# A change to a kernel

A Trainium2 kernel in raw Bass. Each change is traced through the code before it is run; then its result is given, and at the end why.

## The inputs

From the reference program:

~~~python
D_MODEL = 1024
BATCH = 1
SEQ = 1024
DEPTH = 2
DEC_BATCH = 1
DEC_SEQ = 64
PAST_LEN = 256
CHUNK = 64
HEAD_DIM = 64
D_MIX = D_MODEL
RMS_EPS = 1e-6
NEG_INF = -1e30
N_EVEN = (DEPTH + 1) // 2
N_ODD = DEPTH // 2
H_A = (D_MIX // 2) // HEAD_DIM
KVH_A = 2
G_A = H_A // KVH_A
WINDOW = 128
A_LEFT = WINDOW // CHUNK
A_KEEP = min(WINDOW, PAST_LEN)
T5_BUCKETS = 32
T5_MAX_DIST = 128
C_B = D_MIX // 2
H_B = C_B // HEAD_DIM
DECAY_LORA = 64
ICLR_LORA = 64
VRES_LORA = 32
GATE_LORA = 128
LNX_EPS = 64e-5
B_SPLITS = (C_B, DECAY_LORA, C_B, C_B, ICLR_LORA, GATE_LORA)
B_PROJ = sum(B_SPLITS)
H_C = (D_MIX // 2) // HEAD_DIM
C_LEFT = 8
C_KEEP = min(C_LEFT * CHUNK, PAST_LEN)
REL_CLIP = 128
C_D = D_MIX // 2
CONV_W = 31
LN_EPS = 1e-5
D_FF = -(-8 * D_MODEL // (3 * 256)) * 256
E_SPLITS = (H_A * HEAD_DIM, KVH_A * HEAD_DIM, KVH_A * HEAD_DIM, B_PROJ)
O_SPLITS = (H_C * HEAD_DIM, H_C * HEAD_DIM, H_C * HEAD_DIM, 2 * C_D)
E_IN = sum(E_SPLITS)
O_IN = sum(O_SPLITS)
~~~

The reference program's inputs, by name, type and shape:

~~~text
x_prompt: float32 [1, 1024, 1024]
x_sample: float32 [1, 64, 1024]
cache_a_k: float32 [1, 1, 128, 2, 64]
cache_a_v: float32 [1, 1, 128, 2, 64]
state_b_wkv: float32 [1, 1, 8, 64, 64]
state_b_shift: float32 [1, 1, 1792]
cache_c_k: float32 [1, 1, 256, 8, 64]
cache_c_v: float32 [1, 1, 256, 8, 64]
state_d_conv: float32 [1, 1, 30, 512]
norm_mix_g: float32 [2, 1024]
norm_ffn_g: float32 [2, 1024]
norm_final_g: float32 [1024]
t5_table: float32 [32, 8]
w_in_e: float32 [1, 1024, 2560]
w_out_e: float32 [1, 1024, 1024]
a_sink: float32 [1, 8]
b_mu: float32 [1, 1792]
b_w0: float32 [1, 512]
b_w2: float32 [1, 64, 512]
b_a0: float32 [1, 512]
b_a2: float32 [1, 64, 512]
b_g2: float32 [1, 128, 512]
b_kk: float32 [1, 512]
b_ka: float32 [1, 512]
b_rk: float32 [1, 8, 64]
b_lnx_w: float32 [1, 512]
b_lnx_b: float32 [1, 512]
b_v0: float32 [0, 512]
b_v1: float32 [0, 512, 32]
b_v2: float32 [0, 32, 512]
w_in_o: float32 [1, 1024, 2560]
w_out_o: float32 [1, 1024, 1024]
c_rel_table: float32 [1, 8, 257]
d_dw_w: float32 [1, 31, 512]
d_dw_b: float32 [1, 512]
d_ln_g: float32 [1, 512]
d_ln_b: float32 [1, 512]
ffn_w_gate: float32 [2, 1024, 2816]
ffn_w_up: float32 [2, 1024, 2816]
ffn_w_down: float32 [2, 2816, 1024]
~~~

## The kernel

This version passes the check below. Parts that the changes do not touch are left out, as marked.

~~~python
from contextlib import ExitStack
import numpy as np
import concourse.bass as bass
from concourse import mybir
F32 = mybir.dt.float32
F32R = mybir.dt.float32r
ACT = mybir.ActivationFunctionType
ALU = mybir.AluOpType
AX = mybir.AxisListType.X
ds = bass.ds
P = 128
D = 1024
KT = D // P
SEQ = 1024
DEC = 64
NT = SEQ + DEC
CHUNK = 64
HD = 64
PAIRS = 4
GROUPS = [(0, 384), (384, 384), (768, 320)]
NG = len(GROUPS)
# ... lines 22 to 25 left out
NPB = 14
# ... lines 27 to 32 left out
LEVELS = 6
C_CACHE = 256
NEG = -1e30
RMS_EPS = 1e-6
LNX_EPS = 64e-5
# ... lines 38 to 44 stand in the diff
def repeat(eng, start, end, body):
    if end - start <= 1:
        for i in range(start, end):
            body(i)
    else:
        with eng.Fori(start, end) as i:
            body(i)
class Chain:
    def __init__(self, eng, sem):
        self.eng, self.sem, self.n, self.extra = eng, sem, 0, 0
    def step(self, ins):
        ins.then_inc(self.sem, 1)
        self.n += 1
        return self.n
    def wait(self, n):
        self.eng.wait_ge(self.sem, self.extra + n)
    def __call__(self, ins):
        self.wait(self.step(ins))
# ... lines 63 to 74 left out
def trunk(nc, d):
    ctx = ExitStack()
    with ctx:
# ... lines 78 to 83 left out
        TMP0 = H0 + 2 * KT * tok
# ... lines 85 to 89 left out
        h_hi = at("h_hi", [P, KT, NT], H0, F32R)
        h_lo = at("h_lo", [P, KT, NT], H0 + KT * tok, F32R)
        sumsq = at("sumsq", [P, NT], TMP0)
        rstd = at("rstd", [P, NT], TMP0 + tok)
        o = TMP0 + 2 * tok
        gate_t = at("gate_t", [P, NG, 384], o)
        up_t = at("up_t", [P, 2, 384], o + 4608)
        hid_t = at("hid_t", [P, 2, 384], o + 7680)
        shift_t = at("shift_t", [P, 2, W1], o)
        sq_t = gate_t
        x = at("x", [P, KT, NT], BIG0)
# ... lines 101 to 108 left out
        w_raw = [at(f"w_raw{s}", [P, KT, P], WR0 + s * 4 * D) for s in range(2)]
        w_hi = [at(f"w_hi{s}", [P, KT, P], WR0 + (2 + s) * 4 * D, F32R) for s in range(2)]
        w_lo = [at(f"w_lo{s}", [P, KT, P], WR0 + (4 + s) * 4 * D, F32R) for s in range(2)]
        cursor = [CO0]
        def whole(t):
            return t[tuple(slice(None) for _ in t.shape)]
# ... lines 115 to 118 left out
        ident = const("ident", [P, P])
        flip = const("flip", [P, P])
        ones = const("ones", [P, P])
        head_ones = const("head_ones", [P, P])
        sa_mask = const("sa_mask", [P, 4, P])
        level_mask = const("level_mask", [P, LEVELS - 1, P])
        gains = const("gains", [P, 5, KT])
        mu = const("mu", [P, NPB])
        shift_in = const("shift_in", [P, NPB])
        shift_out = const("shift_out", [P, 2, NPB])
        rw_par = const("rw_par", [P, PAIRS, 9])
        rc = const("rc", [P, 9])
        conv_par = const("conv_par", [P, 4, TAPS + 3])
        cc = const("cc", [P, TAPS + 3])
        sink = const("sink", [P, 8])
# ... lines 134 to 181 left out
        pick_a = const("pick_a", [P, VEC_A])
        pick_c = const("pick_c", [P, 3, VEC_C])
        table_a = const("table_a", [P, 8])
        table_c = const("table_c", [P, 3, 8])
        vec_sb = const("vec_sb", [P, 2, VEC_C])
# ... lines 187 to 193 stand in the diff
            rw_loaded squashed r_staged low_done sg_ready cum_ready exp_ready ksq_ready
            ss_done root_ready rk_ready bonus_done prep_ready hat_ready tm_done tm_ready ab_done sa_ready
            x_init bt_ready y_done ysb_ready xprod_done xadd akv_done akv_ready wz_done wz_ready reff_done
            r_ready mh_done mdiag_ready hbd_ready mbd_ready s_init s_done s_new yb_done y_stored mean_done
            yc_ready var_done vr_ready vroot_ready zg_done gated state_ready
# ... lines 199 to 201 left out
        sm = {n: sem(n) for n in names}
        w_loaded = [sm["w_loaded0"], sm["w_loaded1"]]
        x_loaded = [sem(f"x_loaded{g}") for g in range(NG)]
        stages = [("w_e", 20, KT, 0), ("w_oe", 8, KT, 0)]
        for k0, kn in FFN_GROUPS:
            stages += [("w_gu0", 2 * kn, KT, 2 * k0), ("w_d0", 8, kn, k0)]
        stages += [("w_o", 20, KT, 0), ("w_oo", 8, KT, 0)]
        for k0, kn in FFN_GROUPS:
            stages += [("w_gu1", 2 * kn, KT, 2 * k0), ("w_d1", 8, kn, k0)]
# ... lines 211 to 223 left out
        def pe_tile(pe, n, slot, kn, hi, lo, before=None):
            pe.wait_ge(sm["w_hi_ready"], n + 1)
            pe.wait_ge(sm["w_lo_ready"], n + 1)
            for g, (c0, cn) in enumerate(GROUPS):
                if not (isinstance(n, int) and n < 2):
                    pe.wait_ge(sm["evac_done"], n * NG + (g + 1 - 2 * NG))
                if before:
                    before(g)
                out = PS[:, NG * slot + g, 0:cn]
                for k in range(kn):
                    w_h, w_l = w_hi[slot][:, k, :], w_lo[slot][:, k, :]
                    a_h, a_l = hi[:, k, c0:c0 + cn], lo[:, k, c0:c0 + cn]
                    pe.matmul(out, w_h, a_h, start=k == 0, stop=False)
# ... lines 237 to 246 stand in the diff
            def pair(j):
                for slot in range(2):
                    pe_tile(pe, 2 * j + (base + slot), slot, kn, hi, lo)
            repeat(pe, 1, count // 2, pair)
        def pe_stats(pe, norm):
            for g, (c0, cn) in enumerate(GROUPS):
                n = norm * NG + g
# ... lines 254 to 261 stand in the diff
            return lambda g: pe.wait_ge(sm["h_lo_ready"], h * KT * NG + KT * (g + 1))
        def hidden_ready(pe, layer, k0, kn):
            return lambda g: pe.wait_ge(sm["hid_lo_ready"], NG * (layer * FT + k0 + kn - 1) + g + 1)
        def sp_tile(sp, s, slot, i):
            name, _, kn, first = stages[s]
            n = i + bases[s]
            if not (isinstance(n, int) and n < 2):
                sp.wait_ge(sm["w_lo_ready"], n - 1)
            src = d[name][i + first, :, :, :] if not name.startswith("w_d") else d[name][i, :, first:first + kn, :]
            sp.dma_start(w_raw[slot][:, 0:kn, :], src).then_inc(w_loaded[slot], 16)
        def sp_first(sp, s):
            if s < len(stages):
                sp_tile(sp, s, 0, 0)
                sp_tile(sp, s, 1, 1)
        def sp_rest(sp, s):
            def pair(j):
                for slot in range(2):
                    sp_tile(sp, s, slot, 2 * j + slot)
            repeat(sp, 1, stages[s][1] // 2, pair)
        def act_hi(act, j, slot, base, kn):
            act.wait_ge(w_loaded[slot], j * 16 + (base // 2 + 1) * 16)
            if not (isinstance(j, int) and base + 2 * j < 2):
                act.wait_ge(sm["product_done"], j * (2 * NG) + (base + slot - 1) * NG)
            act.activation(w_hi[slot][:, 0:kn, :], w_raw[slot][:, 0:kn, :], ACT.Copy).then_inc(sm["w_hi_ready"], 1)
        def act_stage(act, s, work=None):
            _, count, kn, _ = stages[s]
# ... lines 288 to 292 left out
            repeat(act, 0, count // 2 - 1, pair)
            for slot in range(2):
                if work:
                    work(count // 2 - 1, slot)
# ... lines 297 to 299 left out
        def pool_lo(pool, n, slot, kn):
            pool.wait_ge(sm["w_hi_ready"], n + 1)
            pool.tensor_tensor(w_lo[slot][:, 0:kn, :], w_raw[slot][:, 0:kn, :],
                               w_hi[slot][:, 0:kn, :].bitcast(F32), ALU.subtract).then_inc(sm["w_lo_ready"], 1)
        def pool_stage(pool, s, work=None):
            _, count, kn, _ = stages[s]
# ... lines 306 to 311 left out
            repeat(pool, 0, count // 2 - 1, pair)
            for slot in range(2):
                if work:
                    work(count // 2 - 1, slot)
# ... lines 316 to 320 left out
        def wait_x(eng, norm, i, g):
            if norm == 0:
                eng.wait_ge(x_loaded[g], 16)
            else:
                eng.wait_ge(sm["evac_done"], i * NG + (x_from[norm] * NG + g + 1))
        def act_h(act, norm, h, order):
            for i, g in order:
                c0, cn = GROUPS[g]
                wait_x(act, norm, i, g)
                act.activation(h_hi[:, ds(i, 1), c0:c0 + cn], x[:, ds(i, 1), c0:c0 + cn], ACT.Copy,
                               scale=gains[:, norm, ds(i, 1)]).then_inc(sm["h_hi_ready"], 1)
        def dve_h(dve, norm, h, order, first):
            for n, (i, g) in enumerate(order):
                c0, cn = GROUPS[g]
                dve.wait_ge(sm["h_hi_ready"], first + (n + 1))
                dve.scalar_tensor_tensor(h_lo[:, ds(i, 1), c0:c0 + cn], x[:, ds(i, 1), c0:c0 + cn],
                                         gains[:, norm, ds(i, 1)],
                                         h_hi[:, ds(i, 1), c0:c0 + cn].bitcast(F32),
                                         ALU.mult, ALU.subtract).then_inc(sm["h_lo_ready"], 1)
        by_group = [(i, g) for g in range(NG) for i in range(KT)]
        def pool_sq_start(pool, norm):
# ... lines 342 to 357 stand in the diff
                dve.wait_ge(sm["stat_done"], n + 1)
                dve.tensor_scalar(rstd[:, c0:c0 + cn], PS[:, 6 + n % 2, 0:cn], 1.0 / D, RMS_EPS,
                                  ALU.mult, ALU.add).then_inc(sm["stat_read"], 1)
                dve.wait_ge(sm["stat_read"], n + 1)
                dve.reciprocal(rstd[:, c0:c0 + cn], rstd[:, c0:c0 + cn]).then_inc(sm["ms_ready"], 1)
        def act_rstd(act, norm):
            for g, (c0, cn) in enumerate(GROUPS):
                act.wait_ge(sm["ms_ready"], norm * NG + g + 1)
                act.activation(rstd[:, c0:c0 + cn], rstd[:, c0:c0 + cn], ACT.Sqrt).then_inc(sm["rstd_ready"], 1)
        def dve_scaled(dve, n, slot, g, out, signal=True):
            c0, cn = GROUPS[g]
            dve.wait_ge(sm["product_done"], n * NG + (g + 1))
            ins = dve.tensor_tensor(out, PS[:, NG * slot + g, 0:cn], rstd[:, c0:c0 + cn], ALU.mult)
            if signal:
                ins.then_inc(sm["evac_done"], 1)
        PC = SEQ - GROUPS[-1][0]
        def dve_scaled_split(dve, n, slot, out_prompt, out_sample):
            c0, cn = GROUPS[-1]
            dve.wait_ge(sm["product_done"], n * NG + NG)
            dve.tensor_tensor(out_prompt, PS[:, NG * slot + NG - 1, 0:PC], rstd[:, c0:c0 + PC], ALU.mult)
            dve.tensor_tensor(out_sample, PS[:, NG * slot + NG - 1, PC:cn], rstd[:, c0 + PC:NT], ALU.mult)\
               .then_inc(sm["evac_done"], 1)
        def dve_first_rstd(dve, norm):
            dve.wait_ge(sm["rstd_ready"], (norm + 1) * NG)
        def dve_in_even(dve, chain):
# ... lines 383 to 385 left out
            def rwkv_tiles(j):
                for slot in range(2):
                    i = 2 * j + slot
                    for g in range(NG - 1):
                        c0, cn = GROUPS[g]
                        dve_scaled(dve, i + bases[0], slot, g, pb[:, ds(i, 1), 1 + c0:1 + c0 + cn])
                    c0 = GROUPS[-1][0]
# ... lines 393 to 395 left out
            dve.wait_ge(sm["evac_done"], NPB * NG)
            dve.memset(pb[:, :, 0:1], 0.0)
            chain(dve.tensor_copy(pb[:, :, 1 + SEQ:2 + SEQ], shift_in[:, :].unsqueeze(2)))
# ... lines 399 to 401 left out
            for i in range(6):
                for g, (c0, cn) in enumerate(GROUPS):
                    dve_scaled(dve, i + (bases[0] + NPB), i % 2, g, akvq[:, i, c0:c0 + cn])
                for t in range(NPB * i // 6, NPB * (i + 1) // 6):
                    if t >= 2:
                        chain.wait(shifted[t - 2])
                    chain(dve.tensor_tensor(shift_t[:, t % 2, :], pb[:, t, 0:W1], pb[:, t, 1:PBW], ALU.subtract))
                    ins = dve.scalar_tensor_tensor(pb[:, t, 1:PBW], shift_t[:, t % 2, :], mu[:, t:t + 1],
                                                   pb[:, t, 1:PBW], ALU.mult, ALU.add)
                    shifted.append(chain.step(ins))
            chain.wait(shifted[-1])
        def dve_in_odd(dve):
# ... lines 414 to 417 left out
            def attention_tiles(j):
                for slot in range(2):
                    i = 2 * j + slot
                    for g, (c0, cn) in enumerate(GROUPS):
                        dve_scaled(dve, i + bases[s], slot, g, cproj[:, ds(i, 1), c0:c0 + cn])
            repeat(dve, 0, 6, attention_tiles)
            def conv_tiles(j):
# ... lines 425 to 427 left out
                for g, (c0, cn) in enumerate(GROUPS):
                    dve_scaled(dve, n, 0, g, gate_t[:, g, 0:cn])
                for g, (c0, cn) in enumerate(GROUPS):
                    if g == 2:
                        dve.wait_ge(sm["u_ready"], j * NG + 1)
                    dve_scaled(dve, n + 1, 1, g, up_t[:, g % 2, 0:cn])
                    dve.wait_ge(sm["evac_done"], n * NG + (NG + g + 1))
                    dve.wait_ge(sm["gate_ready"], j * NG + (FT * NG + g + 1))
                    if g < NG - 1:
                        dve.tensor_tensor(u_buf[:, ds(j, 1), TAPS - 1 + c0:TAPS - 1 + c0 + cn],
                                          up_t[:, g % 2, 0:cn], gate_t[:, g, 0:cn], ALU.mult)\
                           .then_inc(sm["u_ready"], 1)
                    else:
                        dve.tensor_tensor(u_buf[:, ds(j, 1), TAPS - 1 + c0:TAPS - 1 + SEQ],
                                          up_t[:, g % 2, 0:PC], gate_t[:, g, 0:PC], ALU.mult)
                        dve.tensor_tensor(u_buf[:, ds(j, 1), 2 * (TAPS - 1) + SEQ:UW],
                                          up_t[:, g % 2, PC:cn], gate_t[:, g, PC:cn], ALU.mult)\
# ... lines 445 to 449 left out
        def act_gate(act, func, base):
            def work(j, slot):
                if slot:
                    return
                for g, (c0, cn) in enumerate(GROUPS):
                    act.wait_ge(sm["evac_done"], j * (2 * NG) + (base * NG + g + 1))
                    act.activation(gate_t[:, g, 0:cn], gate_t[:, g, 0:cn], func).then_inc(sm["gate_ready"], 1)
            return work
        def dve_hidden(dve, s, layer, k0, kn):
            def tile(j):
# ... lines 460 to 463 left out
                for g, (c0, cn) in enumerate(GROUPS):
                    dve_scaled(dve, n, 0, g, gate_t[:, g, 0:cn])
                for g, (c0, cn) in enumerate(GROUPS):
                    if g == 2:
                        dve.wait_ge(sm["hid_ready"], j * NG + (v0 + 1))
                    dve_scaled(dve, n + 1, 1, g, up_t[:, g % 2, 0:cn])
                    dve.wait_ge(sm["evac_done"], n * NG + (NG + g + 1))
# ... lines 471 to 473 left out
                    dve.tensor_tensor(hid_t[:, g % 2, 0:cn], up_t[:, g % 2, 0:cn], gate_t[:, g, 0:cn],
# ... lines 475 to 477 left out
        def act_hidden(act, s, layer, k0, kn):
            gate = act_gate(act, ACT.Silu, bases[s])
            def work(j, slot):
# ... lines 481 to 483 left out
                for g, (c0, cn) in enumerate(GROUPS):
                    act.wait_ge(sm["hid_ready"], j * NG + (NG * (layer * FT + k0) + g + 1))
                    act.activation(hid_hi[:, ds(j, 1), c0:c0 + cn], hid_t[:, g % 2, 0:cn], ACT.Copy)\
                       .then_inc(sm["hid_hi_ready"], 1)
            act_stage(act, s, work)
        def pool_hidden(pool, s, layer, k0, kn):
            def work(j, slot):
                if not slot:
                    return
                for g, (c0, cn) in enumerate(GROUPS):
                    pool.wait_ge(sm["hid_hi_ready"], j * NG + (NG * (layer * FT + k0) + g + 1))
                    pool.tensor_tensor(hid_lo[:, ds(j, 1), c0:c0 + cn], hid_t[:, g % 2, 0:cn],
# ... lines 496 to 498 left out
        def dve_residual(dve, s, after=None):
            def pair(j):
                for slot in range(2):
                    i = 2 * j + slot
                    for g, (c0, cn) in enumerate(GROUPS):
                        dve.wait_ge(sm["product_done"], i * NG + (bases[s] * NG + g + 1))
                        dve.tensor_tensor(x[:, ds(i, 1), c0:c0 + cn], PS[:, NG * slot + g, 0:cn],
                                          x[:, ds(i, 1), c0:c0 + cn], ALU.add).then_inc(sm["evac_done"], 1)
                    if after:
                        after(i)
            repeat(dve, 0, KT // 2, pair)
        def concat_source(layer, i, g):
            c0, cn = GROUPS[g]
# ... lines 512 to 523 left out
        def dve_concat(dve, layer, first):
            for n, (i, g) in enumerate(by_group):
                dve.wait_ge(sm["h_hi_ready"], first + n + 1)
                for (a, b), src in concat_source(layer, i, g):
                    ins = dve.tensor_tensor(h_lo[:, i, a:b], src, h_hi[:, i, a:b].bitcast(F32), ALU.subtract)
# ... lines 529 to 614 left out
        def rwkv_pe(pe):
# ... lines 616 to 621 left out
            def pair(m):
# ... lines 623 to 628 left out
                spread(head_ones[:, :], slice(0, P), kt_[:, 0:W1], 0).then_inc(sm["ss_done"], 1)
                pe.wait_ge(sm["rk_ready"], m + 1)
                spread(head_ones[:, :], slice(0, P), kk_[:, 0:W1], 3).then_inc(sm["bonus_done"], 1)
# ... lines 632 to 634 left out
                spread(head_ones[:, :], slice(0, P), at_rt[:, 1, 0:W1], 0).then_inc(sm["mean_done"], 1)
                pe.wait_ge(sm["yc_ready"], m + 1)
                spread(head_ones[:, :], slice(0, P), kt_[:, 0:W1], 3).then_inc(sm["var_done"], 1)
# ... lines 638 to 733 left out
        def rwkv_dve(dve, chain):
# ... lines 735 to 742 left out
            def prep(m):
# ... lines 744 to 754 left out
                chain.wait(n)
# ... lines 756 to 778 left out
            def wave(m, w):
                q = 3 * m + w
                for blk, n, c0 in wave_runs(w):
                    ends = decay_end[:, 2 * (WAVE * w + blk):2 * (WAVE * w + blk + n)]
                    for i, src in enumerate((bt_, kt_)):
                        ins = dve.tensor_tensor(
# ... lines 785 to 818 left out
                for blk, n, c0 in wave_runs(w):
                    ins = dve.tensor_tensor(r_eff[:, blk:blk + n, :].rearrange("p b c -> p (b c)"),
# ... lines 821 to 825 left out
                for r in halves:
                    for p in range(2):
                        ins = dve.tensor_tensor(
# ... lines 829 to 832 left out
                for c in range(2 * WAVE if w < 2 else 2 * WAVE - 1):
                    dve.wait_ge(sm["s_done"], 17 * m + (6 * w + c + 1))
                    to = 2 * WAVE if w == 2 and c == 3 else c + 1
                    dve.tensor_tensor(s_bd[:, to, :], PS[:, 5, 0:P], h_bd[:, c, :], ALU.add).then_inc(sm["s_new"], 1)
# ... lines 837 to 876 left out
        def att_pe(pe, cfg):
# ... lines 878 to 898 left out
            def pair(m):
# ... lines 900 to 932 left out
                def values(u):
# ... lines 934 to 938 left out
                    count = (width + P - 1) // P
# ... lines 940 to 955 left out
        def att_act(act, cfg):
# ... lines 957 to 965 left out
            def pair(m):
# ... lines 967 to 983 left out
                def evac(u):
# ... lines 985 to 987 left out
                    whole = width // P
# ... lines 989 to 1003 left out
        def att_pool(pool, cfg, chain):
# ... lines 1005 to 1010 left out
            def pair(m):
# ... lines 1012 to 1019 left out
                if not cfg["sink"]:
                    pool.wait_ge(sm["z_ready"], m + 1)
                    pool.tensor_copy(cc[:, :], conv_par[:, ds(m, 1), :].rearrange("p a c -> p (a c)"))\
# ... lines 1023 to 1027 left out
        def att_dve(dve, cfg, chain, taps=None):
            mem, nb = cfg["mem"], cfg["nb"]
            if cfg["sink"]:
                chain(dve.tensor_scalar(neg_sink[:, :], sink[:, :], -1.0, None, ALU.mult))
# ... lines 1032 to 1041 left out
            if cfg["unit0"] == 0:
                for i, (credit, count) in enumerate(((sm["st_done"], 2), (sm["pt_done"], TURN_CREDIT),
                                                     (sm["pt_ev"], 2), (sm["pv_done"], 2), (sm["o_ev"], 2))):
                    dve.memset(mem["stat"][:, i // 4, i % 4:i % 4 + 1], 0.0).then_inc(credit, count)
                dve.wait_ge(sm["o_ev"], 2)
            def pair(m):
# ... lines 1048 to 1051 left out
                def scores(u):
# ... lines 1053 to 1059 left out
                    for c0 in range(0, width, 512):
                        cn = min(512, width - c0)
                        steps["scores"] = chain.step(dve.scalar_tensor_tensor(
                            mem["s"][0:rows, i, c0:c0 + cn], PS[0:rows, 2 * (u % 2) + c0 // 512, 0:cn],
                            HD ** -0.5, mem["bias"][0:rows, ds(2 * m + h, 1), bias0 + c0:bias0 + c0 + cn]
                            .rearrange("p a c -> p (a c)"), ALU.mult, ALU.add))
                def maximum(u):
                    i = u % cfg["slots"]
                    rows, _, _, width = unit_shape(cfg, u // 2)
                    chain.wait(steps["scores"])
# ... lines 1070 to 1078 left out
                def total(u):
# ... lines 1080 to 1082 left out
                    steps["total"] = chain.step(dve.tensor_tensor(st[0:rows, i, 1:2], st[0:rows, i, 1:2],
                                                                  st[0:rows, i, 3:4], ALU.add))
                def inverse(u):
                    i = u % cfg["slots"]
                    rows = unit_shape(cfg, u // 2)[0]
                    if cfg["sink"]:
                        chain.wait(steps["total"])
                    else:
                        dve.wait_ge(sm["exp_done"], UNITS * m + (U0 + u + 1))
                    steps["inverse"] = chain.step(dve.reciprocal(st[0:rows, i, 2:3], st[0:rows, i, 1:2]))
                def scale(u):
                    i = u % cfg["slots"]
                    rows, _, _, width = unit_shape(cfg, u // 2)
                    chain.wait(steps["inverse"])
# ... lines 1097 to 1105 left out
                if cfg["sink"]:
# ... lines 1107 to 1113 left out
        def conv_taps(chain, dve):
            zc = mem_c["zc"]
            last = {}
            def taps(m, part):
                if part is None:
                    chain.wait(last["tap"])
# ... lines 1120 to 1123 left out
                for t in range(TAPS * part // (2 * UNITS), TAPS * (part + 1) // (2 * UNITS)):
                    src = u_buf[:, ds(m, 1), t:t + ZW].rearrange("p a c -> p (a c)")
                    if t == 0:
                        ins = dve.tensor_scalar(zc[:, :], src, cc[:, 0:1], cc[:, TAPS:TAPS + 1], ALU.mult, ALU.add)
                    else:
                        chain.wait(last["tap"])
                        ins = dve.scalar_tensor_tensor(zc[:, :], src, cc[:, t:t + 1], zc[:, :], ALU.mult, ALU.add)
                    last["tap"] = chain.step(ins)
# ... lines 1132 to 1135 left out
        def ln_pe(pe):
            for src, bank, done in ((z_buf, 0, sm["lnm_done"]), (ln_t, 4, sm["lnv_done"])):
                for i in range(4):
                    if bank:
                        pe.wait_ge(sm["lnq_ready"], i + 1)
                    for g in range(4):
                        last = pe.matmul(PS[:, bank + g, 0:QN], ones[:, :], src[:, i, g * QN:(g + 1) * QN],
                                         start=i == 0, stop=i == 3)
                last.then_inc(done, 1)
        def ln_dve(dve, chain):
            dve.wait_ge(sm["lnm_done"], 1)
            for i in range(4):
                dve.scalar_tensor_tensor(quarters(z_buf[:, i, :]), PS[:, 0:4, 0:QN], -1.0 / 512,
                                         quarters(z_buf[:, i, :]), ALU.mult, ALU.add).then_inc(sm["lnc_ready"], 1)
            dve.wait_ge(sm["lnv_done"], 1)
            chain(dve.tensor_scalar(quarters(ln_r[:, :]), PS[:, 4:8, 0:QN], 1.0 / 512, LN_EPS, ALU.mult, ALU.add))
# ... lines 1152 to 1159 left out
        def ln_act(act):
            act.wait_ge(sm["lnr_ready"], 1)
            act.activation(ln_r[:, :], ln_r[:, :], ACT.Sqrt).then_inc(sm["lnz_ready"], 1)
            for i in range(4):
                act.wait_ge(sm["lnc_ready"], 4 + i + 1)
                act.activation(z_buf[:, i, :], z_buf[:, i, :], ACT.Silu, scale=conv_par[:, i, TAPS + 1:TAPS + 2],
                               bias=conv_par[:, i, TAPS + 2:TAPS + 3]).then_inc(sm["silu_ready"], 1)
        flat = "p a c -> p (a c)"
        cfg_a = dict(nb=2, cache=1, mem=mem_a, sink=True, unit0=0, hk=0, bias0=0, q0=0, v0=0, chain=54,
# ... lines 1169 to 1172 left out
        cfg_c = dict(nb=5, cache=2, mem=mem_c, sink=False, unit0=PAIRS * UNITS, hk=160, bias0=10, q0=8, v0=2,
                     chain=26 + 18 + 31, slots=3, lag=1, turns=1, shared_v=False,
                     keys=lambda m, c0, cn: cproj[:, ds(m, 1), c0:c0 + cn].rearrange(flat),
                     kslot=lambda m: ds(m, 1),
                     q=lambda m: cproj[:, ds(m + 8, 1), :].rearrange(flat),
                     v=lambda m: cproj[:, ds(m + 4, 1), :].rearrange(flat),
                     vc=lambda m: mem_c["v_cache"][:, :, ds(m * P, P)])
# ... lines 1180 to 1196 stand in the diff
            sp_rest(sp, 0)
            sp_first(sp, 1)
            sp.wait_ge(sm["vec_stored"], 16)
            sp.wait_ge(sm["barrier"], 4)
            for t, name in ((wa2, "wa2"), (g2, "g2"), (x0_mask, "x0_mask"), (state_in, "state_in")):
                sp.dma_start(whole(t), d[name]).then_inc(sm["rw_loaded"], 16)
# ... lines 1203 to 1207 left out
            def attention_loads(mem, which, nb, length, kc, vc):
                for hd in range(8):
                    src = bass.AP(tensor=vec_home, offset=(which * 8 + hd) * VEC_C, ap=[[1, P], [1, nb * P]])
# ... lines 1211 to 1213 left out
            attention_loads(mem_a, 0, 2, VEC_A, "a_kc", "a_vc")
            sp.wait_ge(sm["barrier"], 12)
            for g, (c0, cn) in enumerate(GROUPS):
                sp.dma_start(x[:, :, c0:c0 + cn], d["x"][:, :, c0:c0 + cn]).then_inc(x_loaded[g], 16)
            sp_rest(sp, 1)
            for s in range(2, S_IN[1]):
                sp_first(sp, s)
                sp_rest(sp, s)
            sp_first(sp, S_IN[1])
            sp.wait_ge(sm["evac_done"], (x_from[2] + KT) * NG)
            sp.dma_start(x_home, x[:, :, :]).then_inc(sm["x_saved"], 16)
            sp_rest(sp, S_IN[1])
            sp_first(sp, S_IN[1] + 1)
            sp.wait_ge(sm["barrier"], 16)
            sp.dma_start(u_buf[:, :, TAPS - 1 + SEQ:2 * (TAPS - 1) + SEQ], d["conv_in"]).then_inc(sm["cstate_loaded"], 16)
            attention_loads(mem_c, 1, 5, VEC_C, "c_kc", "c_vc")
# ... lines 1230 to 1234 left out
            for g, (c0, cn) in enumerate(GROUPS):
                sp.dma_start(x[:, :, c0:c0 + cn], x_home[:, :, c0:c0 + cn]).then_inc(x_loaded[g], 16)
            sp_rest(sp, S_IN[1] + 1)
            for s in range(S_IN[1] + 2, len(stages)):
                sp_first(sp, s)
                sp_rest(sp, s)
            for g, (c0, cn) in enumerate(GROUPS):
                sp.wait_ge(sm["y_ready"], KT * (g + 1))
                sp.dma_start(d["out_y"][:, :, c0:c0 + cn], x[:, :, c0:c0 + cn]).then_inc(sm["stored"], 16)
# ... lines 1244 to 1260 stand in the diff
            sync_all("pe", pe)
            att_pe(pe, cfg_a)
            sync_all("pe", pe)
            pe_stage(pe, 1, h_hi, h_lo, h_groups_first(pe, 1))
            for n, (sg, sd, k0, kn) in enumerate(groups0):
                pe_stage(pe, sg, h_hi, h_lo, None if n else h_groups_first(pe, 2), norm=None if n else 1)
                pe_stage(pe, sd, hid_hi, hid_lo, hidden_ready(pe, 0, k0, kn))
            pe_stage(pe, S_IN[1], h_hi, h_lo, h_tiles_first(pe, 3), norm=2)
            pe.wait_ge(sm["evac_done"], bases[S_IN[1] + 1] * NG)
# ... lines 1270 to 1273 left out
            sync_all("pe", pe)
            pe_stage(pe, S_IN[1] + 1, h_hi, h_lo, h_groups_first(pe, 4))
            for n, (sg, sd, k0, kn) in enumerate(groups1):
                pe_stage(pe, sg, h_hi, h_lo, None if n else h_groups_first(pe, 5), norm=None if n else 3)
                pe_stage(pe, sd, hid_hi, hid_lo, hidden_ready(pe, 1, k0, kn))
# ... lines 1279 to 1288 stand in the diff
            rwkv_act(act)
            sync_all("act", act)
            att_act(act, cfg_a)
            sync_all("act", act)
            act_concat(act, 0)
            act_stage(act, 1)
            def ffn(layer, groups, norm, h):
                act.wait_ge(sm["product_done"], bases[groups[0][0]] * NG)
                act_h(act, norm, h, by_group)
                act_rstd(act, norm)
# ... lines 1299 to 1305 left out
            def conv_gate(j, slot):
                if slot:
                    return
                for g, (c0, cn) in enumerate(GROUPS):
                    act.wait_ge(sm["evac_done"], j * (2 * NG) + ((bases[S_IN[1]] + 12) * NG + g + 1))
                    act.activation(gate_t[:, g, 0:cn], gate_t[:, g, 0:cn], ACT.Sigmoid).then_inc(sm["gate_ready"], 1)
            base = bases[S_IN[1]]
            def splits(j):
                for slot in range(2):
                    act_hi(act, j, slot, base + 2, KT)
            def conv_pair(j):
                for slot in range(2):
                    conv_gate(j, slot)
                    act_hi(act, j, slot, base + 14, KT)
# ... lines 1320 to 1322 left out
            for slot in range(2):
                conv_gate(conv_pair_last, slot)
                act_hi(act, 0, slot, bases[S_IN[1] + 1], KT)
# ... lines 1326 to 1331 left out
            act_stage(act, S_IN[1] + 1)
            ffn(1, groups1, 3, 5)
            act_rstd(act, 4)
        @block.gpsimd
        def _(pool):
# ... lines 1337 to 1348 stand in the diff
            sync_all("pool", pool)
            att_pool(pool, cfg_a, chain)
            sync_all("pool", pool)
            pool_sq_start(pool, 1)
            pool_stage(pool, 1, squares(1))
# ... lines 1354 to 1369 left out
                last = n == len(groups1) - 1
                if last:
                    pool_sq_start(pool, 4)
                pool_stage(pool, sd, squares(4) if last else None)
# ... lines 1374 to 1385 stand in the diff
            rwkv_dve(dve, chain)
            sync_all("dve", dve)
            att_dve(dve, cfg_a, chain)
            sync_all("dve", dve)
            dve_concat(dve, 0, KT * NG)
            for g in range(NG):
                dve.wait_ge(x_loaded[g], 32)
            dve_residual(dve, 1)
            def ffn(layer, groups, norm, h):
                dve_h(dve, norm, h, by_group, h * KT * NG)
                dve_rstd(dve, norm)
                dve_first_rstd(dve, norm)
                for n, (sg, sd, k0, kn) in enumerate(groups):
                    dve_hidden(dve, sg, layer, k0, kn)
                    last = n == len(groups) - 1 and layer == 0
                    dve_residual(dve, sd, (lambda i: dve_h(dve, 2, 3, [(i, g) for g in range(NG)],
                                                           i * NG + 3 * KT * NG)) if last else None)
            ffn(0, groups0, 1, 2)
            dve_in_odd(dve)
            dve.wait_ge(sm["evac_done"], bases[S_IN[1] + 1] * NG)
# ... lines 1406 to 1413 left out
            dve_concat(dve, 1, 4 * KT * NG)
            for g in range(NG):
                dve.wait_ge(x_loaded[g], 48)
# ... lines 1417 to 1419 left out
            for g, (c0, cn) in enumerate(GROUPS):
                dve.wait_ge(sm["rstd_ready"], 4 * NG + g + 1)
                for i in range(KT):
                    dve.scalar_tensor_tensor(x[:, i, c0:c0 + cn], x[:, i, c0:c0 + cn], gains[:, 4, i:i + 1],
                                             rstd[:, c0:c0 + cn], ALU.mult, ALU.mult).then_inc(sm["y_ready"], 1)
# ... lines 1425 to 1429 left out
def shape_constants():
# ... lines 1431 to 1433 left out
    before, upto = same & (s < t), same & (s <= t)
    c = {"ident": np.eye(P), "flip": np.eye(P)[::-1], "ones": np.ones((P, P)), "head_ones": s // HD == t // HD,
         "sa_mask": np.stack([before, upto, before, upto], 1)}
    def off_diagonal(b):
        return (s // (2 * b) == t // (2 * b)) & (s // b % 2 == 0) & (t // b % 2 == 1)
    c["level_mask"] = np.stack([off_diagonal(2 ** l) for l in range(1, LEVELS)], 1)
    c["x0_mask"] = np.stack([off_diagonal(1).T, off_diagonal(1)], 1)
    rel = np.arange(VEC_A) - 255
# ... lines 1442 to 1447 left out
    c["pick_a"] = i[:, None] == bucket[None, :]
    dist = np.clip(639 - np.arange(VEC_C), -128, 128) + 128
    c["pick_c"] = (np.arange(3 * P)[:, None] == dist[None, :]).reshape(3, P, VEC_C).transpose(1, 0, 2)
# ... lines 1451 to 1455 left out
def lay_out(a):
# ... lines 1457 to 1471 left out
    f["gains"] = np.stack([v.reshape(KT, P).T for v in g], 1)
    f["mu"] = a["b_mu"][0][cols].reshape(NPB, P).T
    f["shift_in"] = a["state_b_shift"][0, 0][cols].reshape(NPB, P).T
# ... lines 1475 to 1477 left out
    f["rw_par"] = np.stack([v.reshape(PAIRS, P).T for v in par], 2)
    par = list(a["d_dw_w"][0]) + [a["d_dw_b"][0], a["d_ln_g"][0], a["d_ln_b"][0]]
    f["conv_par"] = np.stack([v.reshape(4, P).T for v in par], 2)
    f["sink"] = np.broadcast_to(a["a_sink"][0][HEAD_ORDER], (P, 8))
    table = np.zeros((P, 8), np.float32)
    table[:32] = a["t5_table"][:, HEAD_ORDER]
    f["table_a"] = table
    table = np.zeros((3 * P, 8), np.float32)
    table[:257] = a["c_rel_table"][0].T
    f["table_c"] = table.reshape(3, P, 8).transpose(1, 0, 2)
# ... lines 1488 to 1497 left out
OUTPUTS = {"out_y": (P, KT, NT), "out_akv": (P, 2, 192), "out_state": (P, 2, PAIRS, HD), "out_shift": (P, 2, NPB),
# ... lines 1499 to 1525 left out
~~~

## The check

Each version is built for the chip and then run in the instruction-level simulator with its race detector on. The run must end, and the outputs must be finite and agree with the reference within bounds. A version can fail by a data race, a semaphore race, a deadlock, NaN or inf, wrong values, a read of memory that it has not written, or a refusal by the build. The simulator fills memory that was never written with NaN and refuses most reads of bytes that still belong to an earlier tile.

## Change 1, to the kernel above

~~~diff
--- before.py
+++ after.py
@@ -38,7 +38,7 @@
 LN_EPS = 1e-5
 DECAY = float(np.exp(-0.5))
 TAPS = 31
-N_CONST = 16 * 16
+N_CONST = 15 * 16
 UW = 2 * (TAPS - 1) + NT
 ZW = UW - (TAPS - 1)
 VEC_A, VEC_C = 384, 768
@@ -187,7 +187,7 @@
         PS = ctx.enter_context(nc.psum_tensor("PS", [P, 8, 512], F32))
         x_home = nc.dram_tensor("x_home", (P, KT, NT), F32, kind="Internal").ap()
         vec_home = nc.dram_tensor("vec_home", (2, 8, VEC_C), F32, kind="Internal")
-        names = """consts_loaded w_loaded0 w_loaded1 w_hi_ready w_lo_ready product_done evac_done
+        names = """first_sums gains_loaded consts_loaded w_loaded0 w_loaded1 w_hi_ready w_lo_ready product_done evac_done
             h_hi_ready h_lo_ready sq_done sum_done stat_done stat_read ms_ready rstd_ready gate_ready
             u_ready hid_ready hid_hi_ready hid_lo_ready dve_chain act_chain pool_chain barrier stored x_saved y_ready
             vec_done vec_copied vec_stored
@@ -237,10 +237,12 @@
                     pe.matmul(out, w_h, a_l, start=False, stop=False)
                     last = pe.matmul(out, w_l, a_h, start=False, stop=k == kn - 1)
                 last.then_inc(sm["product_done"], 1)
-        def pe_stage(pe, s, hi, lo, before=None, norm=None):
+        def pe_stage(pe, s, hi, lo, before=None, norm=None, between=None):
             _, count, kn, _ = stages[s]
             base = bases[s]
             pe_tile(pe, base, 0, kn, hi, lo, before)
+            if between:
+                between()
             if norm is not None:
                 pe_stats(pe, norm)
             pe_tile(pe, base + 1, 1, kn, hi, lo)
@@ -254,8 +256,11 @@
                 pe.wait_ge(sm["sum_done"], 3 * (norm + 1) + (norm + 1) * KT * NG)
                 if n >= 2:
                     pe.wait_ge(sm["stat_read"], n - 1)
+                if norm == 0:
+                    pe.wait_ge(sm["first_sums"], 1)
+                    pe.matmul(PS[:, 6 + n % 2, 0:cn], ones[:, :], rstd[:, c0:c0 + cn], start=True, stop=False)
                 pe.matmul(PS[:, 6 + n % 2, 0:cn], ones[:, :], sumsq[:, c0:c0 + cn],
-                          start=True, stop=True).then_inc(sm["stat_done"], 1)
+                          start=norm > 0, stop=True).then_inc(sm["stat_done"], 1)
         def h_tiles_first(pe, h):
             return lambda g: pe.wait_ge(sm["h_lo_ready"], h * KT * NG + (KT - 1) * NG + g + 1)
         def h_groups_first(pe, h):
@@ -342,16 +347,30 @@
             if norm:
                 pool.wait_ge(sm["stat_done"], norm * NG)
             pool.memset(sumsq[:, :], 0.0).then_inc(sm["sum_done"], 3)
-        def pool_sq(pool, norm, i):
+        def pool_sq(pool, norm, i, count=1):
             for g, (c0, cn) in enumerate(GROUPS):
                 done = 3 * (norm + 1) + norm * KT * NG + g
                 wait_x(pool, norm, i, g)
                 pool.wait_ge(sm["sum_done"], i * NG + (done - 2))
                 pool.tensor_tensor(sq_t[:, g, 0:cn], x[:, ds(i, 1), c0:c0 + cn], x[:, ds(i, 1), c0:c0 + cn],
-                                   ALU.mult).then_inc(sm["sq_done"], 1)
+                                   ALU.mult).then_inc(sm["sq_done"], count)
                 pool.wait_ge(sm["sq_done"], i * NG + (norm * KT * NG + g + 1))
                 pool.tensor_tensor(sumsq[:, c0:c0 + cn], sumsq[:, c0:c0 + cn], sq_t[:, g, 0:cn],
-                                   ALU.add).then_inc(sm["sum_done"], 1)
+                                   ALU.add).then_inc(sm["sum_done"], count)
+        POOL_SQ = 3
+        def dve_first_squares(dve, chain):
+            for g, (c0, cn) in enumerate(GROUPS):
+                dve.tensor_tensor(rstd[:, c0:c0 + cn], x[:, POOL_SQ, c0:c0 + cn], x[:, POOL_SQ, c0:c0 + cn], ALU.mult)
+                n = []
+                for i in range(POOL_SQ + 1, KT):
+                    t = hid_t[:, i % 2, 0:cn]
+                    if len(n) >= 2:
+                        chain.wait(n[-2])
+                    k = chain.step(dve.tensor_tensor(t, x[:, i, c0:c0 + cn], x[:, i, c0:c0 + cn], ALU.mult))
+                    chain.wait(k)
+                    n.append(chain.step(dve.tensor_tensor(rstd[:, c0:c0 + cn], rstd[:, c0:c0 + cn], t, ALU.add)))
+                chain.wait(n[-1])
+            dve.tensor_copy(up_t[:, 0, 0:1], rstd[:, 0:1]).then_inc(sm["first_sums"], 1)
         def dve_rstd(dve, norm):
             for g, (c0, cn) in enumerate(GROUPS):
                 n = norm * NG + g
@@ -1180,17 +1199,18 @@
         block = ctx.enter_context(nc.Block())
         @block.sync
         def _(sp):
+            sp.dma_start(whole(gains), d["gains"]).then_inc(sm["gains_loaded"], 16)
+            for g, (c0, cn) in enumerate(GROUPS):
+                sp.dma_start(x[:, :, c0:c0 + cn], d["x"][:, :, c0:c0 + cn]).then_inc(x_loaded[g], 16)
+                if g < 2:
+                    sp_tile(sp, 0, g, g)
             n_const = 0
-            for name, t in (("ident", ident), ("flip", flip), ("ones", ones), ("head_ones", head_ones),
-                            ("sa_mask", sa_mask), ("level_mask", level_mask), ("gains", gains), ("mu", mu),
-                            ("shift_in", shift_in), ("rw_par", rw_par), ("conv_par", conv_par), ("sink", sink),
-                            ("pick_a", pick_a), ("pick_c", pick_c), ("table_a", table_a), ("table_c", table_c)):
+            for name, t in (("ones", ones), ("pick_a", pick_a), ("pick_c", pick_c), ("table_a", table_a),
+                            ("table_c", table_c), ("mu", mu), ("shift_in", shift_in), ("rw_par", rw_par),
+                            ("ident", ident), ("flip", flip), ("head_ones", head_ones), ("sa_mask", sa_mask),
+                            ("level_mask", level_mask), ("conv_par", conv_par), ("sink", sink)):
                 sp.dma_start(whole(t), d[name]).then_inc(sm["consts_loaded"], 16)
                 n_const += 16
-                if name == "gains":
-                    for g, (c0, cn) in enumerate(GROUPS):
-                        sp.dma_start(x[:, :, c0:c0 + cn], d["x"][:, :, c0:c0 + cn]).then_inc(x_loaded[g], 16)
-                    sp_first(sp, 0)
             assert n_const == N_CONST
             sp.wait_ge(sm["vec_copied"], 3)
             sp.dma_start(vec_home.ap().rearrange("a h c -> h a c"), vec_sb[0:8, :, :]).then_inc(sm["vec_stored"], 16)
@@ -1244,17 +1264,18 @@
             sp.wait_ge(sm["stored"], 96 + 48)
         @block.tensor
         def _(pe):
-            pe.wait_ge(sm["consts_loaded"], N_CONST)
-            pe.matmul(PS[0:8, 7, 0:VEC_A], table_a[:, :], pick_a[:, :], start=True, stop=True).then_inc(sm["vec_done"], 1)
-            for n, c0 in enumerate(range(0, VEC_C, 512)):
-                pe.wait_ge(sm["vec_copied"], n + 1)
-                cn = min(512, VEC_C - c0)
-                for k in range(3):
-                    last = pe.matmul(PS[0:8, 7, 0:cn], table_c[:, k, :], pick_c[:, k, c0:c0 + cn],
-                                     start=k == 0, stop=k == 2)
-                last.then_inc(sm["vec_done"], 1)
-            pe.wait_ge(sm["vec_copied"], 3)
-            pe_stage(pe, 0, h_hi, h_lo, h_groups_first(pe, 0), norm=0)
+            def bias_values():
+                pe.wait_ge(sm["consts_loaded"], N_CONST)
+                pe.matmul(PS[0:8, 7, 0:VEC_A], table_a[:, :], pick_a[:, :], start=True, stop=True).then_inc(sm["vec_done"], 1)
+                for n, c0 in enumerate(range(0, VEC_C, 512)):
+                    pe.wait_ge(sm["vec_copied"], n + 1)
+                    cn = min(512, VEC_C - c0)
+                    for k in range(3):
+                        last = pe.matmul(PS[0:8, 7, 0:cn], table_c[:, k, :], pick_c[:, k, c0:c0 + cn],
+                                         start=k == 0, stop=k == 2)
+                    last.then_inc(sm["vec_done"], 1)
+                pe.wait_ge(sm["vec_copied"], 3)
+            pe_stage(pe, 0, h_hi, h_lo, h_groups_first(pe, 0), norm=0, between=bias_values)
             pe.wait_ge(sm["evac_done"], bases[1] * NG)
             sync_all("pe", pe)
             rwkv_pe(pe)
@@ -1279,10 +1300,11 @@
             pe_stats(pe, 4)
         @block.scalar
         def _(act):
-            act.wait_ge(sm["consts_loaded"], N_CONST)
+            act.wait_ge(sm["gains_loaded"], 16)
             act_h(act, 0, 0, by_group)
             act_hi(act, 0, 0, 0, KT)
             act_hi(act, 0, 1, 0, KT)
+            act.wait_ge(sm["consts_loaded"], N_CONST)
             act_rstd(act, 0)
             act_stage(act, 0)
             sync_all("act", act)
@@ -1337,12 +1359,12 @@
             chain = Chain(pool, sm["pool_chain"])
             def squares(norm):
                 return lambda j, slot: pool_sq(pool, norm, 2 * j + slot)
-            pool.wait_ge(sm["consts_loaded"], N_CONST)
             pool_sq_start(pool, 0)
             pool_lo(pool, 0, 0, KT)
             pool_lo(pool, 1, 1, KT)
-            for i in range(KT):
-                pool_sq(pool, 0, i)
+            for i in range(POOL_SQ):
+                pool_sq(pool, 0, i, 1 if i < POOL_SQ - 1 else 1 + KT - POOL_SQ)
+            pool.wait_ge(sm["consts_loaded"], N_CONST)
             pool_stage(pool, 0)
             sync_all("pool", pool)
             rwkv_pool(pool, chain)
@@ -1374,12 +1396,15 @@
         @block.vector
         def _(dve):
             chain = Chain(dve, sm["dve_chain"])
+            dve.wait_ge(sm["gains_loaded"], 16)
+            dve_h(dve, 0, 0, by_group, 0)
+            dve_first_squares(dve, chain)
+            dve.wait_ge(sm["consts_loaded"], N_CONST)
             for n, (which, c0, cn) in enumerate(((0, 0, VEC_A), (1, 0, 512), (1, 512, VEC_C - 512))):
                 dve.wait_ge(sm["vec_done"], n + 1)
                 if n == 0:
                     chain(dve.memset(vec_sb[0:8, 0, :], 0.0))
                 dve.tensor_copy(vec_sb[0:8, which, c0:c0 + cn], PS[0:8, 7, 0:cn]).then_inc(sm["vec_copied"], 1)
-            dve_h(dve, 0, 0, by_group, 0)
             dve_in_even(dve, chain)
             dve.wait_ge(sm["evac_done"], bases[1] * NG)
             sync_all("dve", dve)
~~~

### Trace

1. Hunks in order.
- N_CONST goes from 256 to 240.
- New semaphores `first_sums` and `gains_loaded`.
- `pe_stage` gains a `between` hook after the first `pe_tile`.
- `pe_stats` for norm 0 waits on `first_sums` and adds a matmul of `ones` with `rstd` into PS bank 6/7. The `sumsq` matmul then has `start=False`.
- `pool_sq` gains `count`. `POOL_SQ = 3`. New `dve_first_squares` writes `rstd`, `hid_t`, `up_t[:,0,0:1]` and uses `dve_chain`.
- SP loads `gains` on its own semaphore, interleaves x with tiles 0 and 1, then loads 15 constants.
- PE moves the bank 7 bias matmuls and the `consts_loaded` wait into `between`.
- ACT waits `gains_loaded` first and `consts_loaded` later.
- Pool squares only i = 0..2, and its `consts_loaded` wait moves later.
- DVE runs `dve_h` and `dve_first_squares` before the `vec_sb` copies.

2. Constant count. The tuple holds ones, pick_a, pick_c, table_a, table_c, mu, shift_in, rw_par, ident, flip, head_ones, sa_mask, level_mask, conv_par, sink. That is 15 names, so 240, and the assert holds. Every waiter asks for the full 240. `gains_loaded` has one DMA and waits of 16. `sp_tile(sp,0,g,g)` for g = 0, 1 equals the old `sp_first(sp,0)`, with n < 2 and no wait. The semaphore total cannot be formed, since lines 199 to 201 are left out.

3. Readers of constants before the moved waits. PE's first tile reads only w and h. `pe_stats` reads `ones` after `bias_values` has waited for 240. ACT's `act_h` reads `gains` behind `gains_loaded`, and `act_hi` reads no constant. Pool's early work reads `w_raw`, `w_hi` and x. DVE's `dve_h` reads `gains` behind its own wait, and `mu` and `shift_in` come after the `consts_loaded` wait. No early read is uncovered.

4. Pool counts, norm 0. The memset gives `sum_done` = 3, and `done = 3 + g`. The wait before the square is `3i + g + 1`, and the `sq_done` wait is also `3i + g + 1`. After i = 0 and 1, `sum_done` = 9 and `sq_done` = 6. For i = 2 the count is 6.
- g = 0: waits `sum_done` ≥ 7 (the add of i=1, g=0). The square takes `sq_done` from 6 to 12. The wait ≥ 7 is met only by that increment. The add takes `sum_done` from 9 to 15.
- g = 1: waits `sum_done` ≥ 8, the add of i=1, g=1. The square takes `sq_done` from 12 to 18. The wait is `sq_done` ≥ 8.
- g = 2: the square takes `sq_done` to 24, and the wait is ≥ 9.

The totals are `sq_done` = 24 and `sum_done` = 27. These match PE's wait of 3 + 24 = 27 and norm 1's base of 24.

5. Does the `sq_done` wait still guard the add for i = 2? At g = 1 the semaphore already stands at 12 from the g = 0 square, which Pool waited for. `pool.wait_ge(sm["sq_done"], 8)` therefore passes at once, whether or not the g = 1 square has finished. The add `sumsq += sq_t[:, 1, 0:384]` reads what the immediately preceding Pool instruction writes, and no wait covers that write. At g = 2 the wait ≥ 9 is met in the same way, so the read of `sq_t[:, 2, 0:320]` is unordered too. In the passing code each value was reached exactly by the square in front of the add. The Trainium skill, GPSIMD Engine Reference, says consecutive Pool instructions are no barrier and that completion gates only what waits on the semaphore. Its measured stale read concerns partitions of another core, while here each core keeps its own partitions. The race detector still has no semaphore edge between this write and this read. This is a read-after-write race on `sq_t`, present on every schedule.

6. Is it a semaphore race instead? The wait ≥ 8 is satisfied by the g = 0 increment, which Pool already observed through the wait ≥ 7. No other increment competes to meet it. The value 7 lies inside the jump from 6 to 12, but only one increment can cross it. The semaphore use is deterministic, and the fault is the lost data order.

7. `dve_first_squares`, reads of x. DVE does not wait on `x_loaded`. `dve_h` waited on `h_hi_ready` up to 24, and ACT incremented those after `wait_x` on all three groups, so x is ordered through ACT. Every operand is in SBUF at partition 0, which is legal for DVE.

8. Its chain, g = 0. The first instruction writes `rstd[:, 0:384]` with no increment.
- i = 4: the square goes into `hid_t[:,0]` (step 1), wait 1, then the add (step 2).
- i = 5: `hid_t[:,1]` (step 3), wait 3, then the add (step 4).
- i = 6: waits `n[-2]` = 2 before overwriting `hid_t[:,0]`.
- i = 7: waits 4.
- `chain.wait(n[-1])` = 8 closes the group.

The first add reads `rstd` from the unsignalled write, and each later add reads the previous add's result. In both cases a wait is taken on a later DVE instruction's completion. The Trainium skill, VectorE: DVE Perf Modes, states that one intervening DVE op or a semaphore removes the stale read, and both are present here. The final copy reads `rstd[:,0:1]` after the last wait and writes `up_t`, offset 4608, clear of `sq_t` (offset 0 to 4608) and `hid_t` (offset 7680). `shift_t` overlays this space but is written later, on DVE.

9. Chain numbering. The new function adds 3 × 8 = 24 steps to `chain.n` in unrolled code. The configuration values such as `chain=54` are used in lines left out. The printed `wait` uses `extra + n`, which follows the added steps.

10. PSUM for norm 0. Group g uses bank 6 + g % 2. The `rstd` matmul has `start=True` and the `sumsq` matmul accumulates on the same columns. Bank 7 was freed by `vec_copied` ≥ 3. The g = 2 reuse of bank 6 waits `stat_read` ≥ 1. `dve_rstd` overwrites `rstd[:, c0:c0+cn]` after `stat_done` ≥ g + 1, which is attached to the second matmul. The Trainium skill, TensorE: Matmul & The Clock Gate, states that matmuls end in program order, so the first has finished reading. The sum covers tiles 0 to 2 from Pool and 3 to 7 from DVE, all eight.

11. Deadlock? PE tile 0 needs `h_lo_ready`, which DVE now gives first. `bias_values` needs `vec_copied`, and DVE copies after `first_sums` with no dependence on `pe_stats`. SP waits on `vec_copied` ≥ 3 only after issuing x, tiles 0 and 1 and the constants. ACT reaches `act_hi` before any wait on PE statistics. There is no cycle.

12. Weighing. The counts, PSUM use and progress all close. The fault is step 5: with `count` = 6 the `sq_done` waits of 8 and 9 are already met at 12, so the adds for i = 2, g = 1 and 2 read `sq_t` with no order to the squares that write it. It is certain and falls in the first stage. The forecast is a data race on `sq_t` on Pool. A report of the overshot waits as a semaphore race is the lesser alternative.

Verdict before the run: it fails with a data race (chance of passing: 10 in 100).

### Result

The version failed with a data race.

~~~text
RaceCondition: Single-core race (core 0)
READ(gate_t_53) without proper synchronization with prior op WRITE(gate_t_53) which is Pool instruction #23, but this READ is only synchronized with Pool instructions through #21.
Prior Instruction I-10771 :  PL TensorTensor out=[dt.float32@gate_t_53_set+384:[[1152, 128], [1, 384]]] in=[dt.float32@x_57_set+2560:[[8704, 128], [1, 384]], dt.float32@x_57_set+2560:[[8704, 128], [1, 384]]] op=AluOpType.mult  update:S[sq_done]+=6
Current Instruction I-10773 :  PL TensorTensor out=[dt.float32@sumsq_51_set+384:[[1088, 128], [1, 384]]] in=[dt.float32@sumsq_51_set+384:[[1088, 128], [1, 384]], dt.float32@gate_t_53_set+384:[[1152, 128], [1, 384]]] op=AluOpType.add  update:S[sum_done]+=6
~~~

## Trying a fix

Step 5 found this fault. I-10773 is its g = 1 add at i = 2, reading `gate_t` (alias `sq_t`) at +384; I-10771, Pool #23, is the square. The wait for 8 was met by #21, the g = 0 square. Scaling `g + 1` by `count` gives 12, 18, 24.

~~~diff
--- before.py
+++ after.py
@@ -355,5 +355,5 @@
                 pool.tensor_tensor(sq_t[:, g, 0:cn], x[:, ds(i, 1), c0:c0 + cn], x[:, ds(i, 1), c0:c0 + cn],
                                    ALU.mult).then_inc(sm["sq_done"], count)
-                pool.wait_ge(sm["sq_done"], i * NG + (norm * KT * NG + g + 1))
+                pool.wait_ge(sm["sq_done"], i * NG + (norm * KT * NG + (g + 1) * count))
                 pool.tensor_tensor(sumsq[:, c0:c0 + cn], sumsq[:, c0:c0 + cn], sq_t[:, g, 0:cn],
                                    ALU.add).then_inc(sm["sum_done"], count)
~~~

Each add at i = 2 now waits for exactly the value its own square reaches, from 6 to 12, 18 and 24. With `count` 1 the wait is unchanged, and the totals stay 24 and 27. The `sum_done` waits of 7, 8 and 9 still name the adds of i = 1. The remaining risk is a fault hidden behind this one, such as the unsignalled `rstd` write in `dve_first_squares`, which a later chain wait on the same engine should cover. Chance of passing: 88 in 100.

The patched version passed the check.

The run confirms the forecast: with the wait scaled by `count` the check passes, though the patched version was not run on a chip. The patch cures the fault. It adds no wait and keeps every part of the change, and at `count` 1 it leaves the values as they were. The same line also covers g = 2, where the message had not yet pointed. The check shows no other fault.

## Why change 1 failed

The rule comes from the message: a Pool read must be synchronized with the Pool write before it. Before the change every increment of `sq_done` was 1, so each wait named its own square.

Harm on a chip is unsettled (not run). The measured stale read that step 5 cites is of partitions that a different core wrote. Both instructions here start at partition 0, so each core reads its own writes.

The trace in hindsight. The forecast was right, and step 5 decided it, naming the pair the message reports. Step 6 placed the fault in data order, and the message confirms it. The unordered read at g = 2 was not reached; the repair raises its wait from 9 to 24. Step 2's semaphore total and step 9's chain numbering rested on left-out lines. Step 8 relied on an intervening DVE instruction and a wait on its completion. The patched version keeps all three unchanged and passes, which settles them for the check only, that is, for the build and the simulator.

To carry over. When the size of an increment changes, recompute every wait on that semaphore trip by trip, even where the totals still match. Confirm that no wait can be met before the instruction whose result it waits for has finished.
